# A change to a kernel

A Trainium2 kernel in raw Bass. Each change is traced through the code before it is run; then its result is given, and at the end why.

## The inputs

From the reference program:

~~~python
D_MODEL = 1024
BATCH = 1
SEQ = 256
DEPTH = 2
GRID_W = 64
CTX_LEN = 256
N_MIXERS = 3
N_MOD = 9
D_FF = 2816
MACARON_W = 0.5
NORM_EPS = 1e-6
NEG_INF = -1e9
DA_HEADS = 8
DA_HEAD_DIM = 64
DA_Q_BLOCK = 128
ROPE_BASE = 10000.0
ROPE_PAIRS = DA_HEAD_DIM // 4
NA_HEADS = 16
NA_HEAD_DIM = D_MODEL // NA_HEADS
NA_ROWS = 8
NA_COLS = 16
RW_HEAD = 64
RW_HEADS = D_MODEL // RW_HEAD
RW_DECAY_LORA = 64
RW_AAA_LORA = 64
RW_GATE_LORA = 160
RW_LN_EPS = 64e-5
RMS_EPS = 1e-6
Q_BLOCK = 128
MLA_HEADS = 4
MLA_NOPE = 64
MLA_ROPE = 32
MLA_V = 64
MLA_Q_LORA = 256
MLA_KV_LORA = 128
MLA_WIDTH = MLA_HEADS * MLA_V
ROPE_THETA = 10000.0
GDN_HEADS = 4
GDN_DK = 128
GDN_DV = 128
GDN_CONV = 4
GDN_CHUNK = 64
GDN_WIDTH = GDN_HEADS * GDN_DV
MOBA_HEADS = 4
MOBA_DH = 64
MOBA_BLOCK = 256
MOBA_TOPK = 3
MOBA_WIDTH = MOBA_HEADS * MOBA_DH
T5_BUCKETS = 32
T5_MAX_DIST = 2048
MIX_WIDTH = MLA_WIDTH + GDN_WIDTH + MOBA_WIDTH
IN_COLS = sum(IN_SIZES)
_drawn_inputs = setup_inputs
def setup_inputs(seed=0):
    out = dict(first_inputs(seed))
    for name, value in second_inputs(seed + 1).items():
        if name != "x":
            out[name + "_2"] = value
    return out
def setup_inputs(seed=0):
    import zlib
    import numpy as np
    out = dict(_drawn_inputs(seed))
    spreads = {}
    factors = {'da_subln_g': 3.15,
     'na_rpb': 5.884,
     'norm_w_2': 6.126,
     'mla_q_norm_2': 8.0,
     'mla_kv_norm_2': 8.0,
     'gdn_norm_w_2': 8.0,
     't5_table_2': 3.663,
     'final_norm_w_2': 2.808}
    for name, (base, spread) in spreads.items():
        noise = np.random.default_rng([zlib.crc32(name.encode()), seed]).standard_normal(out[name].shape)
        drawn = base * np.exp(spread * noise) if base else spread * noise
        out[name] = __import__('jax').numpy.asarray(drawn.astype(out[name].dtype))
    for name, factor in factors.items():
        out[name] = (out[name] * factor).astype(out[name].dtype)
    return out
~~~

## The kernel

This version passes the check below. Parts that the changes do not touch are left out, as marked.

~~~python
from contextlib import ExitStack, contextmanager
import numpy as np
import concourse.bass as bass
from concourse import mybir
F32 = mybir.dt.float32
ALU = mybir.AluOpType
ACT = mybir.ActivationFunctionType
AX = mybir.AxisListType
P = 128
D = 1024
DC = D // P
CTX, SEQ = 256, 256
T = CTX + SEQ
TT = T // P
LAYERS = 2
N_MOD = 9
F = 2816
FC = F // P
EPS = 1e-6
GRID_W = 64
ROWS = SEQ // GRID_W
NA_ROWS, NA_COLS = 8, 16
NA_H = 16
RPB_R, RPB_C = 2 * NA_ROWS - 1, 2 * NA_COLS - 1
SPAN = (ROWS - 1) * RPB_C + GRID_W
LAM_INIT = 0.2
NEG = -1e30
IN2 = 3752
MLA_H, NOPE, ROPE, MLA_QK = 4, 64, 32, 96
GH = 4
GN = GH * (SEQ // P)
LEVELS = 7
CONV = 4
TAB = 384
PAD = CONV - 1
CONST_COLS = {}
# ... lines 37 to 99 left out
CONSTS = _constants()
class Tally:
    def __init__(self):
        self.n, self.term = 0, None
    def up(self, k=1):
        self.n += k
        return self.now()
    def now(self):
        return self.n if self.term is None else self.term + self.n
class Banks(Tally):
    def __init__(self, first, count):
        super().__init__()
        self.first, self.count, self.turn = first, count, None
    def take(self):
        bank = self.first + self.n % self.count
        free = self.n // self.count
        if self.turn is not None:
            free = self.turn + free
        return bank, self.up(), free
@contextmanager
def repeat(eng, turns, *tallies):
    with eng.Fori(0, turns) as i:
        before = [t.n for t, _ in tallies]
        for t, per in tallies:
            t.term = i * per
            if isinstance(t, Banks):
                assert per % t.count == 0
                t.turn = i * (per // t.count)
        yield i
        for (t, per), b in zip(tallies, before):
            assert t.n - b == per, (t.n - b, per)
            t.term = None
            if isinstance(t, Banks):
                t.turn = None
            t.n = b + per * turns
def build(nc, A, out, const, tab_dram, dbg=None, stop=None):
    with ExitStack() as ctx:
        def sb(name, shape):
            return ctx.enter_context(nc.sbuf_tensor(name, shape, F32))
        def sem(name):
            return ctx.enter_context(nc.semaphore(name))
        psum = [ctx.enter_context(nc.psum_tensor(f"bank{b}", [P, 512], F32)) for b in range(8)]
        hT = sb("hT", [P, DC, T])
        uT = sb("uT", [P, DC, T])
        big = sb("big", [P, 24 * T])
        yT = sb("yT", [P, DC, T])
        wring = sb("wring", [P, 2, FC * P])
        cst = sb("cst", [P, CONSTS.shape[1]])
        vraw = sb("vraw", [P, 4, P])
        vec = sb("vec", [P, 4, P])
        sc = sb("sc", [P, DC, 2])
        mod = sb("mod", [P, LAYERS, N_MOD * DC, 2])
        coefA = sb("coefA", [P, 6, DC, 2])
        coefG = sb("coefG", [P, 6, DC, 2])
        lamv = sb("lamv", [P, 4 * 64])
        lams = sb("lams", [P, 8])
        stat = sb("stat", [P, 2, 32])
        diag = sb("diag", [P, T])
        sqsum = sb("sqsum", [P, T])
        rstd = sb("rstd", [P, T])
        half = sb("half", [P, 2, T])
        rawb = sb("rawb", [P, 2, NA_H, SPAN])
        maskb = sb("maskb", [P, 2, SEQ])
        prob = sb("prob", [P, 2, 2, T])
        probn = sb("probn", [P, 2, T])
        probT = sb("probT", [P, 2, TT, P])
        negm = sb("negm", [P, 2, 2, 2])
        rsum = sb("rsum", [P, 2, 2, 2])
        brev = sb("brev", [P, 5, SEQ])
        t5w = sb("t5w", [33, 5])
        tline = sb("tline", [5, TAB])
        wuq = sb("wuq", [P, LAYERS, 2, MLA_H * MLA_QK])
        wukv = sb("wukv", [P, LAYERS, 512])
        galog = sb("galog", [P, LAYERS, 2, GH])
        gs = sb("gs", [P, 16, GN])
        fin = yT
        def c(name):
            a, b = CONST_COLS[name]
            return cst[:, a:b]
        bigc = big[:, :].rearrange("p (c t) -> p c t", t=T)
        vtok = big[:, 16 * T:24 * T].rearrange("p (m n) -> p m n", n=D)
        adaw = big[:, :].rearrange("p (s k n) -> p s k n", s=3, k=DC)
        stage = yT[:, :, :].rearrange("p a b -> p (a b)").rearrange("p (m n) -> p m n", n=D)
        at = [0]
        def piece(store, n):
            at[0] += n
            return store[:, at[0] - n:at[0]]
        def three(ap, m):
            return ap.rearrange("p (m n) -> p m n", m=m)
        convin = three(piece(big, 12 * (SEQ + 4)), 12)
        gz = three(piece(big, 4 * SEQ), 4)
        mgate = three(piece(big, 2 * SEQ), 2)
        cgate = three(piece(big, 2 * SEQ), 2)
        attn0 = at[0]
        mbq = three(piece(big, 2 * SEQ), 2)
        mbk = three(piece(big, 2 * SEQ), 2)
        mbv = three(piece(big, 2 * SEQ), 2)
# ... lines 197 to 209 left out
        EG = three(piece(big, GH * P), GH)
# ... lines 211 to 214 left out
        at[0] = 0
        yflat = yT[:, :, :].rearrange("p a b -> p (a b)")
        Xm = three(piece(yflat, GN * P), GN)
        XT = three(piece(yflat, GN * P), GN)
        Ym = three(piece(yflat, GN * P), GN)
        LT = three(piece(yflat, GN * P), GN)
# ... lines 221 to 225 left out
        Um = three(piece(rflat, GN * P), GN)
        prt = prob[:, :, :, :].rearrange("p a b t -> p (a b t)")
        convt = prt[:, 0:2048]
        oraw = three(prt[:, 0:GH * SEQ], GH)
        def v_norm(l, g):
            return vec[:, 0, (l * 6 + g) * DC:(l * 6 + g + 1) * DC]
        V_C, V_CC, V_NW = 96, 104, 112
        V_FIN, V_SUB, V_Q, V_KV, V_GN = 72, 80, 81, 85, 87
        x_in = sem("x_in")
        const_in = sem("const_in")
        vec_in = sem("vec_in")
        misc_in = sem("misc_in")
        rawb_in = sem("rawb_in")
        ada_in = [sem(f"ada_in{s}") for s in range(3)]
        w_in = [sem(f"w_in{s}") for s in range(2)]
        line_out = sem("line_out")
        brev_in = sem("brev_in")
        out_done = sem("out_done")
        gemm_full = sem("gemm_full")
        gemm_free = [sem(f"gemm_free{b}") for b in range(4)]
        ada_done = sem("ada_done")
        small_full = sem("small_full")
        small_free = [sem(f"small_free{b}") for b in range(2)]
        pv_done = sem("pv_done")
        o_taken = sem("o_taken")
        vec_step = sem("vec_step")
        act_step = sem("act_step")
        pool_step = sem("pool_step")
        t5_set = sem("t5_set")
        h_ready = sem("h_ready")
        vec_ready = sem("vec_ready")
        sc_ready = sem("sc_ready")
        line_ready = sem("line_ready")
        sq_ready = sem("sq_ready")
        var_ready = sem("var_ready")
        root_ready = sem("root_ready")
        diag_ready = sem("diag_ready")
        n_ready = sem("n_ready")
        u_ready = sem("u_ready")
        silu_ready = sem("silu_ready")
        silu_used = sem("silu_used")
        g_ready = sem("g_ready")
        y_ready = sem("y_ready")
# ... lines 269 to 285 left out
        def da_items():
            for h in range(8):
                for t in range(TT):
                    nk = CTX if t < CTX // P else T
                    yield dict(
                        q=[bigc[64 * j:64 * j + 64, h, t * P:t * P + P] for j in range(2)],
                        k=[bigc[64 * j:64 * j + 64, 8 + h, 0:nk] for j in range(2)], nk=nk, scale=0.125,
                        v=[vtok[:, kt, h * P:h * P + P] for kt in range(nk // P)], rows=(0, P), cols=t * P)
        def na_items():
            for h in range(NA_H):
                r = 64 * (h % 2)
                for t in range(SEQ // P):
                    yield dict(
                        q=[bigc[r:r + 64, h // 2, CTX + t * P:CTX + t * P + P]], k=[bigc[r:r + 64, 8 + h // 2, :]],
                        nk=T, scale=1.0, na=(h, t),
                        v=[vtok[:, kt, h * 64:h * 64 + 64] for kt in range(TT)], rows=(r, r + 64), cols=t * P)
        def mla_items():
            for h in range(MLA_H):
                r = 64 * (h % 2)
                for t in range(2):
                    nk = (t + 1) * P
                    yield dict(q=[mq[0:MLA_QK, h, t * P:t * P + P]], k=[mk[0:MLA_QK, h, 0:nk]], nk=nk, scale=1.0,
                               bias=brev[:, 4, P * (1 - t):P * (1 - t) + nk],
                               v=[mv[:, kt, h * 64:h * 64 + 64] for kt in range(t + 1)], rows=(r, r + 64), cols=t * P)
        def moba_items():
            for h in range(4):
                r = 64 * (h % 2)
                for t in range(2):
                    nk = (t + 1) * P
                    yield dict(q=[mbq[r:r + 64, h // 2, t * P:t * P + P]], k=[mbk[r:r + 64, h // 2, 0:nk]], nk=nk,
                               scale=1.0, bias=brev[:, h, P * (1 - t):P * (1 - t) + nk],
                               v=[mbv[:, kt, h * 64:h * 64 + 64] for kt in range(t + 1)], rows=(r, r + 64),
                               cols=t * P)
        def item_base(counter, n):
            counter[0] += n
            return counter[0] - n
        HY = [(0, 256), (256, 160), (416, 256)] + [(672 + 256 * b, 256) for b in range(8)] + \
             [(2720, 264), (2984, 256), (3240, 256), (3496, 256)]
        STAGES = ["ada", "ffn00", "da", "ffn01", "ffn10", "na", "ffn11", "hy0", "hy1"]
        run = STAGES if stop is None else STAGES[:STAGES.index(stop) + 1]
        @block.sync
        def _(sp):
            sp.dma_start(cst[:, :], const).then_inc(const_in, 16)
            sp.dma_start(stage[:, 0:2, :], A["ctx"][0].rearrange("(m p) n -> p m n", p=P)).then_inc(x_in, 16)
            sp.dma_start(stage[:, 2:4, :], A["x"][0].rearrange("(m p) n -> p m n", p=P)).then_inc(x_in, 16)
            rows = [(0, 0, A["norm_g"].rearrange("l g (c p) -> (l g c) p", p=P)),
# ... lines 332 to 341 left out
                    (3, 0, A["gdn_conv_w_2"].rearrange("l j (c p) -> (l j c) p", p=P))]
            for tile, r, src in rows:
                sp.dma_start(vraw[r:r + src.shape[0], tile, :], src).then_inc(vec_in, 16)
            views = [A["ada_w"][l].rearrange("(k p) n -> p k n", p=P) for l in range(LAYERS)]
            done = Tally()
            for l in range(LAYERS):
                if l == 0:
                    for s in range(3):
                        sp.dma_start(adaw[:, s], views[0][:, :, s * 512:(s + 1) * 512]).then_inc(ada_in[s], 16)
                    sp.dma_start(lamv[:, :], A["da_lambda"][0].rearrange("(o a) b -> o (a b)", o=1).to_broadcast([P, 256])).then_inc(lam_in, 16)
                    sp.dma_start(t5w[0:32, 0:4], A["t5_table_2"]).then_inc(misc_in, 16)
                    for k in range(LAYERS):
                        sp.dma_start(wuq[:, k], A["mla_w_uq_2"][k].rearrange("(a p) n -> p a n", p=P)).then_inc(misc_in, 16)
                        sp.dma_start(wukv[:, k], A["mla_w_ukv_2"][k]).then_inc(misc_in, 16)
                        sp.dma_start(galog[:, k, 0], A["gdn_A_log_2"][k:k + 1, :].to_broadcast([P, GH])).then_inc(misc_in, 16)
                        sp.dma_start(galog[:, k, 1], A["gdn_dt_bias_2"][k:k + 1, :].to_broadcast([P, GH])).then_inc(misc_in, 16)
                    for t in range(2):
                        base = A["na_rpb"][0, 0, 0, 0:1]
                        for rr in range(2):
                            r = 2 * t + 1 - rr
                            src = bass.AP(tensor=base.tensor, offset=base.offset + (NA_ROWS - 1 - r) * RPB_C + NA_COLS - GRID_W,
                                          ap=[[1, GRID_W], [RPB_R * RPB_C, NA_H], [1, SPAN]])
                            sp.dma_start(rawb[64 * rr:64 * rr + 64, t], src).then_inc(rawb_in, 16)
                first = 1 if l == 0 else 0
                if l == 0:
                    done.n = 0
                with sp.Fori(first, 6) as i:
                    for s in range(3):
                        sp.wait_ge(ada_done, (i * 3 + (18 * l - 2 + s)))
                        sp.dma_start(adaw[:, s], views[l][:, :, bass.ds(i * 1536 + s * 512, 512)]).then_inc(ada_in[s], 16)
            gem = Tally()
            gem.up(DC)
            last = [0, 0]
            def blocks(n, per, load):
                for s in range(2):
                    if last[s]:
                        sp.wait_ge(gemm_full, last[s])
                    load(0, s, s)
                if n > 2:
                    base = gem.n
                    with sp.Fori(1, n // 2) as i:
                        for s in range(2):
                            sp.wait_ge(gemm_full, i * (2 * per) + (base + per * (s + 1) - 2 * per))
                            load(i, s, i * 2 + s)
                gem.up(n * per)
                last[0], last[1] = gem.n - per, gem.n
            def load_ffn(l, s_, T_):
                w1 = A["ffn_w_in"][l, s_].rearrange("(k p) n -> p k n", p=P)
                w2 = A["ffn_w_out"][l, s_].rearrange("(k p) n -> p k n", p=P)
                def up(i, s, b):
                    slot = wring[:, s, 0:DC * 2 * P].rearrange("p (k a n) -> p k a n", k=DC, a=2)
                    for a in range(2):
                        src = w1[:, :, bass.ds(b * P + a * F, P)] if not isinstance(b, int) else w1[:, :, b * P + a * F:b * P + a * F + P]
                        sp.dma_start(slot[:, :, a], src).then_inc(w_in[s], 16)
                def down(i, s, b):
                    slot = wring[:, s, :].rearrange("p (k n) -> p k n", k=FC)
                    for a in range(2):
                        r = slice(a * FC // 2, (a + 1) * FC // 2)
                        src = w2[:, r, bass.ds(b * P, P)] if not isinstance(b, int) else w2[:, r, b * P:b * P + P]
                        sp.dma_start(slot[:, r], src).then_inc(w_in[s], 16)
                blocks(FC, 2, up)
                blocks(DC, 1, down)
            def load_cols(view, width=256):
                def load(i, s, b):
                    slot = wring[:, s, 0:DC * width].rearrange("p (k n) -> p k n", k=DC)
                    for a in range(2):
                        r = slice(a * DC // 2, (a + 1) * DC // 2)
                        src = view[:, r, bass.ds(b * width, width)] if not isinstance(b, int) else view[:, r, b * width:(b + 1) * width]
                        sp.dma_start(slot[:, r], src).then_inc(w_in[s], 16)
                return load
            for st in run:
                if st == "ada":
                    sp.wait_ge(line_ready, 1)
                    sp.dma_start(tab_dram, tline[:, :]).then_inc(line_out, 16)
                    sp.wait_ge(line_out, 16)
                    src = bass.AP(tensor=tab_dram.tensor, offset=tab_dram.offset, ap=[[1, P], [TAB, 5], [1, SEQ]])
# ... lines 418 to 451 left out
            if dbg is not None:
                sp.wait_ge(out_ready, 2)
                sp.dma_start(dbg, hT[:, :, :]).then_inc(out_done, 16)
                sp.wait_ge(out_done, 16)
            if stop is None:
                sp.dma_start(out[0].rearrange("(m p) n -> p m n", p=P), stage[:, 0:2, :]).then_inc(out_done, 16)
                sp.wait_ge(out_done, 16)
        def rep(ap, m):
            return bass.AP(tensor=ap.tensor, offset=ap.offset, ap=[ap.ap[0], [0, m], ap.ap[1]])
        def wide(ap, m):
            return bass.AP(tensor=ap.tensor, offset=ap.offset, ap=[ap.ap[0], ap.ap[1], [0, m]])
        def shape_of(st):
            return (CTX, [1]) if st in ("ffn11", "na") else (0, [0, 1])
        SUB = {"ffn00": (0, 0), "da": (0, 1), "ffn01": (0, 2), "ffn10": (1, 0), "na": (1, 1), "ffn11": (1, 2)}
        ident, flip, ones, upto = c("ident"), c("flip"), c("ones"), c("upto")
        STEPS = MLA_QK ** -0.5
        @block.tensor
        def _(pe):
# ... lines 470 to 474 left out
            def bank(pool, frees):
                b, full, free = pool.take()
                if not (isinstance(free, int) and free == 0):
                    pe.wait_ge(frees[b - pool.first], free)
                return psum[b]
            def gbank():
                return bank(gemm, gemm_free)
            def sbank():
                return bank(small, small_free)
            def stats(groups, nt):
                o = sbank()
                for g, parts in enumerate(groups):
                    for t in range(nt):
                        for k, a in enumerate(parts):
                            ins = mm(o[:, g * nt + t:g * nt + t + 1], a[:, t * P:t * P + P], ones[:, 0:1],
                                     start=(k == 0), stop=(k == len(parts) - 1))
                ins.then_inc(small_full, 1)
            def spread(n):
                pe.wait_ge(diag_ready, tl["diag"].up())
                o = sbank()
                mm(o[:, 0:n], ones, diag[:, 0:n], start=True, stop=True).then_inc(small_full, 1)
            def prenorm(c0):
                o = sbank()
                for k in range(DC):
                    pe.wait_ge(sq_ready, tl["sq"].up())
                    ins = mm(o[:, 0:T - c0], ones, uT[:, k, c0:T], start=(k == 0), stop=(k == DC - 1))
                ins.then_inc(small_full, 1)
            def postnorm(c0):
                pe.wait_ge(sum_ready, tl["sum"].up())
                stats([[sqsum[:, c0:T]]], (T - c0) // P)
                spread(T - c0)
                tl["sq"].up(DC)
            def out_proj(src, c0, turns, nb, per, kc):
                with repeat(pe, turns, (gemm, nb * per), (w_t[0], 32 * nb // 2), (w_t[1], 32 * nb // 2)) as i:
                    for b in range(nb):
                        s = b % 2
                        pe.wait_ge(w_in[s], w_t[s].up(32))
                        w = wring[:, s, 0:kc * per * P].rearrange("p (k n) -> p k n", k=kc)
                        for j in range(per):
                            o = gbank()
                            for k in range(kc):
                                ins = mm(o[:, 0:T - c0], w[:, k, j * P:j * P + P], src[:, k, c0:T],
                                         start=(k == 0), stop=(k == kc - 1))
                            ins.then_inc(gemm_full, 1)
            def attention(items, ocount):
# ... lines 520 to 534 left out
                def turn(i, it):
                    pe.wait_ge(probn_ready, tl["probn"].up())
                    o = sbank()
                    for kt in range(it["nk"] // P):
                        ins = nc.tensor.transpose(o[:, kt * P:kt * P + P], probn[:, i % 2, kt * P:kt * P + P], ident)
                    ins.then_inc(small_full, 1)
                def values(i, it):
                    if i % 4 == 0:
                        b, full, free = opsum.take()
                        obank[0] = psum[b]
                        if opsum.n > 2:
                            pe.wait_ge(o_taken, opsum.n - 2)
                    pe.wait_ge(probT_ready, tl["probT"].up())
                    r0, r1 = it["rows"]
                    for kt, v in enumerate(it["v"]):
                        ins = mm(obank[0][r0:r1, it["cols"]:it["cols"] + P], v, probT[:, i % 2, kt, :],
                                 start=(kt == 0), stop=(kt == len(it["v"]) - 1))
                    ins.then_inc(pv_done, 1)
# ... lines 553 to 562 left out
            def hybrid(l):
                def step_v(k=1):
                    pe.wait_ge(v_hyb, tl["vh"].up(k))
                def step_a(k=1):
                    pe.wait_ge(a_act, tl["aa"].up(k))
# ... lines 568 to 600 left out
                for t in range(2):
                    ins = mm(o[:, 2 + t:3 + t], half[:, 1, t * P:t * P + P], ones[:, 0:1], start=True, stop=True)
                ins.then_inc(small_full, 1)
                spread(SEQ)
                spread(SEQ)
# ... lines 606 to 626 left out
                for p in range(2):
                    step_a()
                    o = sbank()
                    mm(o[0:MLA_QK, :], c("rot96")[0:MLA_QK, :], mq[0:MLA_QK, 2 * p:2 * p + 2, :],
                       start=True, stop=True).then_inc(small_full, 1)
                step_a(2)
                o = sbank()
                mm(o[0:MLA_QK, 0:SEQ], c("rot96")[0:MLA_QK, :], mk[0:MLA_QK, 0, :], start=True,
                   stop=True).then_inc(small_full, 1)
                step_v(5)
                if l == 0:
# ... lines 638 to 652 left out
                o = sbank()
                mm(o[:, 0:GN], upto, gs[:, 9, :], start=True, stop=True).then_inc(small_full, 1)
                for t in range(2):
                    o = gbank()
# ... lines 657 to 699 left out
                def tiles(f):
                    o = gbank()
                    for h in range(GH):
                        pairs = f(h)
                        for k, (a, b) in enumerate(pairs):
                            ins = mm(o[:, h * P:h * P + P], a, b, start=(k == 0), stop=(k == len(pairs) - 1))
                    ins.then_inc(gemm_full, 1)
# ... lines 707 to 728 left out
                            ins = mm(o[:, j * SEQ:j * SEQ + SEQ], w[:, k, j * P:j * P + P], yc[:, k, :],
                                     start=(k == 0), stop=(k == DC - 1))
                    ins.then_inc(gemm_full, 1)
            tl["g"].up(2)
            pe.wait_ge(const_in, 16)
            pe.wait_ge(vec_in, 16 * 12)
            o = sbank()
            for j, r in enumerate((128, 89, 72, 96)):
                ins = nc.tensor.transpose(o[:, j * P:j * P + r], vraw[0:r, j, :], ident[0:r, 0:r])
            ins.then_inc(small_full, 1)
            pe.wait_ge(x_in, 32)
            for k in range(DC):
                o = gbank()
                for t in range(TT):
                    ins = nc.tensor.transpose(o[:, t * P:t * P + P], stage[:, t, k * P:k * P + P], ident)
                ins.then_inc(gemm_full, 1)
            pe.wait_ge(misc_in, 16 * 9)
            pe.wait_ge(t5_set, 1)
            o = sbank()
            mm(o[0:5, 0:TAB], t5w[:, :], c("hot")[0:33, :], start=True, stop=True).then_inc(small_full, 1)
            pe.wait_ge(sc_ready, 1)
            for l in range(LAYERS):
                with pe.Fori(0, 6) as i:
                    for s in range(3):
                        pe.wait_ge(ada_in[s], i * 16 + (6 * l + 1) * 16)
                        for j in range(4):
                            for k in range(DC):
                                ins = mm(psum[7 - l][:, bass.ds(i * 24 + (s * 4 + j) * 2, 2)],
                                         adaw[:, s, k, j * P:j * P + P], sc[:, k, :], start=(k == 0), stop=(k == DC - 1))
                        ins.then_inc(ada_done, 1)
            for st in run:
                c0, streams = shape_of(st)
                if st.startswith("ffn"):
                    prenorm(c0)
                    u0 = tl["u"].n
                    tl["u"].up(DC * len(streams))
                    with repeat(pe, FC // 2, (gemm, 4), (w_t[0], 32), (w_t[1], 32)) as i:
                        for s in range(2):
                            pe.wait_ge(w_in[s], w_t[s].up(32))
                            w = wring[:, s, 0:DC * 2 * P].rearrange("p (k n) -> p k n", k=DC)
                            for a in range(2):
                                o = gbank()
                                for k in range(DC):
                                    if s == 0 and a == 0:
                                        pe.wait_ge(u_ready, u0 + len(streams) * (k + 1))
                                    ins = mm(o[:, 0:T - c0], w[:, k, a * P:a * P + P], uT[:, k, c0:T],
                                             start=(k == 0), stop=(k == DC - 1))
                                ins.then_inc(gemm_full, 1)
                    pe.wait_ge(g_ready, tl["g"].up(FC))
                    out_proj(bigc, c0, 2, 4, 1, FC)
                    postnorm(c0)
                elif st in ("da", "na"):
# ... lines 781 to 783 left out
                    for q0 in (c0, 0):
                        with repeat(pe, 2, (gemm, 4), (w_t[0], 32), (w_t[1], 32)) as i:
                            for s in range(2):
                                pe.wait_ge(w_in[s], w_t[s].up(32))
# ... lines 788 to 798 left out
                    with repeat(pe, 2, (gemm, 8), (w_t[0], 32), (w_t[1], 32), *more) as i:
                        for s in range(2):
                            pe.wait_ge(w_in[s], w_t[s].up(32))
                            w = wring[:, s, 0:DC * 256].rearrange("p (k n) -> p k n", k=DC)
                            for t in range(TT):
# ... lines 804 to 808 left out
                                if st == "da":
                                    o = sbank()
                                    mm(o[:, 0:SEQ], c("rot"), bigc[:, bass.ds(i * 8 + s * 4 + t, 1), CTX:T],
                                       start=True, stop=True).then_inc(small_full, 1)
                    pe.wait_ge(v_ready, tl["v"].up(16))
                    if st == "da":
# ... lines 815 to 837 left out
        def _(act):
# ... lines 839 to 841 left out
            def do(ins, *signals):
                ins.then_inc(act_step, 1)
                act.wait_ge(act_step, own.up())
                for s in signals:
                    act.sem_inc(s, 1)
            A_ = nc.scalar.activation
            def product(pool=None):
                pool = pool or gemm
                b, full, _ = pool.take()
                act.wait_ge(gemm_full if pool is gemm else small_full, full)
                return psum[b], (gemm_free if pool is gemm else small_free)[b - pool.first]
            def root(n):
                act.wait_ge(var_ready, tl["var"].up())
                do(A_(stat[:, 0, 0:n], stat[:, 0, 0:n], ACT.Sqrt), root_ready)
            def root_wide(streams):
                for s in streams:
                    act.wait_ge(var_ready, tl["var"].up())
                    r = rstd[:, s * CTX:s * CTX + SEQ]
                    do(A_(r, r, ACT.Sqrt), root_ready)
            def squares(c0):
                for k in range(DC):
                    act.wait_ge(h_ready, tl["h"].up())
                    do(A_(uT[:, k, c0:T], hT[:, k, c0:T], ACT.Square), sq_ready)
            def shift(l, sub, streams):
                for k in range(DC):
                    for s in streams:
                        act.wait_ge(n_ready, tl["n"].up())
                        u = uT[:, k, s * CTX:s * CTX + SEQ]
                        do(A_(u, u, ACT.Identity, bias=mod[:, l, 3 * sub * DC + k, s:s + 1]), u_ready)
            def outputs(c0, turns, per):
                with repeat(act, turns, (gemm, per), (own, 2 * per)) as i:
                    for j in range(per):
                        o, free = product()
                        k = bass.ds(i * per + j, 1)
                        do(A_(yT[:, k, c0:T], o[:, 0:T - c0].rearrange("p (a n) -> p a n", a=1), ACT.Copy))
                        do(A_(uT[:, k, c0:T], o[:, 0:T - c0].rearrange("p (a n) -> p a n", a=1), ACT.Square),
                           free, sq_ready)
            def attention(items):
                items = list(items)
                def exps(i, it):
                    act.wait_ge(negm_ready, tl["negm"].up())
                    if i >= 2:
                        act.wait_ge(probn_ready, tl["probn"].now() + i - 1)
                    for j in range(len(it["q"])):
                        o, free = product()
                        do(A_(prob[:, i % 2, j, 0:it["nk"]], o[:, 0:it["nk"]], ACT.Exp, bias=negm[:, i % 2, 1, j:j + 1],
                              scale=it["scale"], accum_out=rsum[:, i % 2, 0, j:j + 1]), free)
                    act.sem_inc(exp_ready, 1)
                def turned(i, it):
                    o, free = product(small)
                    if i >= 2:
                        act.wait_ge(pv_done, tl["pv"].now() + i - 1)
                    nk = it["nk"]
                    do(A_(probT[:, i % 2, 0:nk // P, :], o[:, 0:nk].rearrange("p (a n) -> p a n", n=P), ACT.Copy),
                       free, probT_ready)
# ... lines 897 to 903 left out
            def skip_small(n):
                small.up(n)
            def hybrid(l):
                def step_v(k=1):
                    act.wait_ge(v_hyb, tl["vh"].up(k))
                squares(CTX)
                root_wide([1])
# ... lines 911 to 979 left out
                for t in range(2):
                    o, free = product()
                    do(A_(LT[:, 4 * t:4 * t + 4, :], o[:, :].rearrange("p (a n) -> p a n", n=P), ACT.Copy), free, a_act)
                for m in range(1, LEVELS):
                    step_v()
                    for t in range(2):
                        o, free = product()
                        do(A_(Ym[:, 4 * t:4 * t + 4, :], o[:, :].rearrange("p (a n) -> p a n", n=P), ACT.Copy),
                           free, a_act)
                    gemm.up(2 if m == LEVELS - 1 else 4)
                step_v()
                def keep(dst):
                    o, free = product()
                    do(A_(dst, o[:, :].rearrange("p (a n) -> p a n", n=P), ACT.Copy), free, a_act)
                keep(Um[:, 0:4, :])
                keep(S1)
                keep(oraw[:, :, 0:P])
                gemm.up()
                step_v()
                keep(Um[:, 4:8, :])
                o, free = product()
                do(A_(oraw[:, :, P:2 * P], o[:, :].rearrange("p (a n) -> p a n", n=P), ACT.Copy), free)
                do(A_(uT[:, 0:4, 0:SEQ], oraw, ACT.Square), a_act)
                root(8)
                small.up(3)
                step_v()
                gemm.up(4)
            tl["g"].up()
            act.wait_ge(vec_ready, 1)
            do(A_(sc[:, :, 0], vec[:, 0, V_CC:V_CC + DC], ACT.Silu))
            do(A_(sc[:, :, 1], vec[:, 0, V_C:V_C + DC], ACT.Silu), sc_ready)
            small.up(2)
            gemm.up(DC)
            act.wait_ge(lam_exp, 1)
            do(A_(lams[:, 2:4], lams[:, 0:2], ACT.Exp), lam_exp)
            for st in run:
                c0, streams = shape_of(st)
                if st in SUB:
                    l, sub = SUB[st]
                    squares(0 if st == "na" else c0)
                    root_wide([0, 1] if st == "na" else streams)
                    small.up()
                    shift(l, sub, [0, 1] if st == "na" else streams)
                if st.startswith("ffn"):
                    with repeat(act, FC // 2, (gemm, 4), (own, 2), (tl["g"], 2)) as i:
                        for s in range(2):
                            o, _ = product()
                            act.wait_ge(g_ready, tl["g"].now())
                            tl["g"].up()
                            do(A_(half[:, s, 0:T - c0], o[:, 0:T - c0], ACT.Silu), silu_ready)
                            gemm.up()
                    outputs(c0, 2, 4)
                    root((T - c0) // P)
                    small.up(2)
                elif st in ("da", "na"):
                    for which, q0 in enumerate((c0, 0)):
                        with repeat(act, 2, (gemm, 4), (own, 4)) as i:
                            for j in range(4):
                                o, free = product()
                                do(A_(bigc[:, bass.ds(i * 4 + (8 * which + j), 1), q0:T],
                                      o[:, 0:T - q0].rearrange("p (a n) -> p a n", a=1), ACT.Copy,
                                      scale=0.125 if st == "na" and which == 0 else 1.0), free, qkv_ready)
                    gemm.up(16)
# ... lines 1043 to 1045 left out
                    if st == "da":
                        for h in range(8):
                            act.wait_ge(o_ready, h + 1)
                            do(A_(uT[:, h, :], bigc[:, h, :], ACT.Square), sq_ready)
                        root(8 * TT)
# ... lines 1051 to 1066 left out
        def _(dve):
# ... lines 1068 to 1070 left out
            V = nc.vector
            def do(ins, *signals):
                ins.then_inc(vec_step, 1)
                dve.wait_ge(vec_step, own.up())
                for s in signals:
                    dve.sem_inc(s, 1)
            def product(pool=None):
                pool = pool or gemm
                b, full, _ = pool.take()
                dve.wait_ge(gemm_full if pool is gemm else small_full, full)
                return psum[b], (gemm_free if pool is gemm else small_free)[b - pool.first]
            def norm_stats(n, means):
                o, free = product(small)
                for a, b, inv, eps in means:
                    do(V.tensor_scalar(stat[:, 0, a:b], o[:, a:b], inv, eps, ALU.mult, ALU.add))
                dve.sem_inc(free, 1)
                dve.sem_inc(var_ready, 1)
                dve.wait_ge(root_ready, tl["root"].up())
                do(V.reciprocal(stat[:, 1, 0:n], stat[:, 0, 0:n]))
            def spread(a, nt):
                do(V.tensor_tensor(diag[:, 0:nt * P].rearrange("p (a n) -> p a n", n=P), rep(ident, nt),
                                   wide(stat[:, 1, a:a + nt], P), ALU.mult), diag_ready)
                return product(small)
            def stt(out_, in0, scalar, in1, op0=ALU.mult, op1=ALU.mult):
                return V.scalar_tensor_tensor(out=out_, in0=in0, scalar=scalar, in1=in1, op0=op0, op1=op1)
            def stream_norm(c0, streams):
                o, free = product(small)
                for s in streams:
                    a = s * CTX
                    do(V.tensor_scalar(rstd[:, a:a + SEQ], o[:, a - c0:a - c0 + SEQ], 1.0 / D, EPS, ALU.mult, ALU.add),
                       var_ready)
                dve.sem_inc(free, 1)
                for s in streams:
                    dve.wait_ge(root_ready, tl["root"].up())
                    r = rstd[:, s * CTX:s * CTX + SEQ]
                    do(V.reciprocal(r, r))
            def prenorm(i6, c0, streams):
                stream_norm(c0, streams)
                for k in range(DC):
                    for s in streams:
                        a = s * CTX
                        do(stt(uT[:, k, a:a + SEQ], hT[:, k, a:a + SEQ], coefA[:, i6, k, s:s + 1],
                               rstd[:, a:a + SEQ]), n_ready)
            def residual(i6, c0, streams):
# ... lines 1115 to 1131 left out
                dve.sem_inc(free, 1)
            def attention(items, take):
                items = list(items)
                def table(i, it):
                    h, t = it["na"]
                    if i >= 2:
                        dve.wait_ge(gemm_full, gemm.n)
                    m = maskb[:, t, :].rearrange("p (r n) -> p r n", r=ROWS)
                    raw = rawb[:, t, h, 0:1]
                    raw = bass.AP(tensor=raw.tensor, offset=raw.offset, ap=[raw.ap[0], [RPB_C, ROWS], [1, GRID_W]])
                    do(V.tensor_tensor(m, raw, rep(c("win"), ROWS), ALU.mult))
                    do(V.tensor_tensor(m, m, rep(c("notwin"), ROWS), ALU.add), bias_ready)
                def peak(i, it):
                    for j in range(len(it["q"])):
                        o, _ = product()
                        do(V.reduce_max(negm[:, i % 2, 0, j:j + 1], o[:, 0:it["nk"]], AX.X))
                    n = len(it["q"])
                    do(V.tensor_scalar(negm[:, i % 2, 1, 0:n], negm[:, i % 2, 0, 0:n], -it["scale"], None, ALU.mult),
                       negm_ready)
                def normalise(i, it):
# ... lines 1152 to 1154 left out
                    if i >= 2:
                        dve.wait_ge(small_full, small.n + i - 1)
                    if n == 2:
                        do(V.tensor_scalar(lams[:, 5:6], rsum[:, b, 1, 1:2], lams[:, 4:5], None, ALU.mult))
# ... lines 1159 to 1164 left out
                def output(i):
                    if i % 4 == 3:
                        dve.wait_ge(pv_done, tl["pv"].now() + i + 1)
                        take(i // 4, psum[6 + obank[0] % 2])
                        obank[0] += 1
# ... lines 1170 to 1185 left out
            def hybrid(l):
                def step_a(k=1):
                    dve.wait_ge(a_act, tl["aa"].up(k))
# ... lines 1189 to 1235 left out
                do(V.tensor_tensor(mk[64:96, :, :], rep(half[64:96, 0, 0:SEQ], 4), rep(half[64:96, 1, 0:SEQ], 4),
                                   ALU.add), v_hyb)
                def take(k, o):
                    gate = (mgate if k < 2 else cgate)[:, k % 2, :]
                    do(V.tensor_tensor(yc[:, (0, 1, 6, 7)[k], :], o[:, 0:SEQ], gate, ALU.mult), o_taken)
# ... lines 1241 to 1259 left out
                def g2(j):
                    return gs[:, j, :].rearrange("p (a n) -> p a n", a=2)
# ... lines 1262 to 1308 left out
                def level(m):
                    a = CONST_COLS["lowT"][0] + m * P
                    return rep(cst[:, a:a + P], GN)
# ... lines 1312 to 1335 left out
                for p in range(2):
                    r, free = spread(4 * p, 4)
                    x = oraw[:, 2 * p:2 * p + 2, :]
                    do(stt(x, x, vec[:, 1, V_GN + l:V_GN + l + 1], r[:, :].rearrange("p (a n) -> p a n", a=2)), free)
                    do(V.tensor_tensor(yc[:, 2 + 2 * p:4 + 2 * p, :], x, gz[:, 2 * p:2 * p + 2, :], ALU.mult))
                dve.sem_inc(v_hyb, 1)
                for b in range(4):
                    o, free = product()
                    x = hT[:, 2 * b:2 * b + 2, CTX:T]
                    do(V.tensor_tensor(x, x, o[:, :].rearrange("p (a n) -> p a n", a=2), ALU.add), free, h_ready,
                       h_ready)
            dve.sem_inc(g_ready, 2)
            do(V.memset(t5w[0:32, 4:5], 0.0))
            do(V.memset(t5w[32:33, :], 1.0), t5_set)
            o, free = product(small)
            for j, r in enumerate((128, 89, 72, 96)):
                do(V.tensor_copy(vec[:, j, 0:r], o[:, j * P:j * P + r]))
            dve.sem_inc(free, 1)
            dve.sem_inc(vec_ready, 1)
            for k in range(DC):
                o, free = product()
                do(V.tensor_copy(hT[:, k, :], o[:, :]), free, h_ready)
            o, free = product(small)
            do(V.tensor_copy(tline[:, :], o[0:5, 0:TAB]), free, line_ready)
            dve.wait_ge(lam_in, 16)
            for j in range(2):
                do(V.tensor_tensor_reduce(half[:, 0, 0:64], lamv[:, 128 * j:128 * j + 64],
                                          lamv[:, 128 * j + 64:128 * j + 128], 1.0, 0.0, ALU.mult, ALU.add,
                                          lams[:, j:j + 1]))
            dve.sem_inc(lam_exp, 1)
            dve.wait_ge(lam_exp, 2)
            do(V.tensor_tensor(lams[:, 4:5], lams[:, 3:4], lams[:, 2:3], ALU.subtract))
            do(V.tensor_scalar(lams[:, 4:5], lams[:, 4:5], -LAM_INIT, None, ALU.add))
            do(V.tensor_scalar(lams[:, 6:7], vec[:, 1, V_SUB:V_SUB + 1], 1.0 - LAM_INIT, None, ALU.mult))
            for l in range(LAYERS):
                dve.wait_ge(ada_done, 18 * (l + 1))
                do(V.tensor_tensor(mod[:, l], psum[7 - l][:, 0:2 * N_MOD * DC].rearrange("p (a n) -> p a n", n=2),
                                   wide(vec[:, 1 + l, 0:N_MOD * DC], 2), ALU.add))
                for sub in range(3):
                    i6 = 3 * l + sub
                    m = mod[:, l]
                    do(stt(coefA[:, i6], m[:, (3 * sub + 1) * DC:(3 * sub + 2) * DC, :], 1.0, wide(v_norm(l, 2 * sub), 2),
                           ALU.add, ALU.mult))
                    do(stt(coefG[:, i6], m[:, (3 * sub + 2) * DC:(3 * sub + 3) * DC, :], 1.0 if sub == 1 else 0.5,
                           wide(v_norm(l, 2 * sub + 1), 2)))
            for st in run:
                c0, streams = shape_of(st)
                if st in SUB:
                    l, sub = SUB[st]
                    both = st == "na"
                    prenorm(3 * l + sub, 0 if both else c0, [0, 1] if both else streams)
                    tl["sq"].up(DC)
                if st.startswith("ffn"):
                    with repeat(dve, FC // 2, (gemm, 4), (own, 2), (tl["silu"], 2)) as i:
                        for s in range(2):
                            _, free_a = product()
                            o, free_b = product()
                            dve.wait_ge(silu_ready, tl["silu"].up())
                            do(V.tensor_tensor(bigc[:, bass.ds(i * 2 + s, 1), c0:T],
                                               half[:, s:s + 1, 0:T - c0],
                                               o[:, 0:T - c0].rearrange("p (a n) -> p a n", a=1), ALU.mult),
                               free_a, free_b, g_ready)
                    gemm.up(8)
                    residual(3 * l + sub, c0, streams)
                elif st in ("da", "na"):
                    gemm.up(16)
                    more = [(small, 8)] if st == "da" else []
                    with repeat(dve, 2, (gemm, 8), (own, 8 + (24 if st == "da" else 0)), *more) as i:
                        for s in range(2):
                            for t in range(TT):
                                o, free = product()
                                do(V.tensor_copy(vtok[:, t, bass.ds(i * 512 + s * 256, 256)], o[:, 0:256]), free, v_ready)
                                if st == "da":
                                    o, free = product(small)
# ... lines 1410 to 1414 left out
                    if st == "da":
                        def take(k, o):
                            do(V.tensor_copy(bigc[:, k, :], o[:, :]), o_taken, o_ready)
                    else:
                        dve.wait_ge(rawb_in, 16 * 4)
                        def take(k, o):
                            do(V.tensor_copy(bigc[:, k, CTX:T], o[:, 0:SEQ]), o_taken, on_ready)
                    attention(da_items() if st == "da" else na_items(), take)
                    if st == "da":
                        tl["sq"].up(8)
# ... lines 1425 to 1432 left out
            if stop is None:
                stream_norm(CTX, [1])
                for k in range(DC):
                    do(stt(uT[:, k, CTX:T], hT[:, k, CTX:T], vec[:, 1, V_FIN + k:V_FIN + k + 1], rstd[:, CTX:T]))
                dve.sem_inc(v_hyb, 1)
            else:
                dve.sem_inc(out_ready, 1)
INS = ["x", "c", "ctx", "c_ctx", "ada_w", "ada_b", "norm_g", "ffn_w_in", "ffn_w_out", "da_w_in", "da_w_out",
       "da_lambda", "da_subln_g", "na_w_in", "na_w_out", "na_rpb", "norm_w_2", "w_in_2", "mla_q_norm_2",
       "mla_w_uq_2", "mla_kv_norm_2", "mla_w_ukv_2", "gdn_conv_w_2", "gdn_A_log_2", "gdn_dt_bias_2",
       "gdn_norm_w_2", "w_out_2", "t5_table_2", "final_norm_w_2"]
def kernel(**inputs):
    import concourse.bacc as bacc
    from concourse.bass_utils import run_bass_kernel_spmd
    nc = bacc.Bacc("TRN2", target_bir_lowering=False, num_devices=1)
    arrays, A = {}, {}
    for name in INS:
        a = np.ascontiguousarray(inputs[name])
        arrays[f"in_{name}"] = a
        A[name] = nc.dram_tensor(f"in_{name}", a.shape, F32, kind="ExternalInput").ap()
    arrays["in_constants"] = CONSTS
    const = nc.dram_tensor("in_constants", CONSTS.shape, F32, kind="ExternalInput").ap()
    tab = nc.dram_tensor("distance_lines", (5, TAB), F32).ap()
    out = nc.dram_tensor("out_rows", (1, SEQ, D), F32, kind="ExternalOutput").ap()
    build(nc, A, out, const, tab)
    r = run_bass_kernel_spmd(nc, [arrays], core_ids=[0])
    return r.results[0]["out_rows"]
~~~

## The check

Each version is built for the chip and then run in the instruction-level simulator with its race detector on. The run must end, and the outputs must be finite and agree with the reference within bounds. A version can fail by a data race, a semaphore race, a deadlock, NaN or inf, wrong values, a read of memory that it has not written, or a refusal by the build. The simulator fills memory that was never written with NaN and refuses most reads of bytes that still belong to an earlier tile.

## Change 1, to the kernel above

~~~diff
--- before.py
+++ after.py
@@ -132,7 +132,7 @@
             if isinstance(t, Banks):
                 t.turn = None
             t.n = b + per * turns
-def build(nc, A, out, const, tab_dram, dbg=None, stop=None):
+def build(nc, A, out, const, tab_dram, rows_dram, dbg=None, stop=None):
     with ExitStack() as ctx:
         def sb(name, shape):
             return ctx.enter_context(nc.sbuf_tensor(name, shape, F32))
@@ -172,7 +172,7 @@
         wukv = sb("wukv", [P, LAYERS, 512])
         galog = sb("galog", [P, LAYERS, 2, GH])
         gs = sb("gs", [P, 16, GN])
-        fin = yT
+        modraw = probn[0:N_MOD * DC, 0, :].rearrange("p (l s n) -> p l s n", l=LAYERS, s=2)
         def c(name):
             a, b = CONST_COLS[name]
             return cst[:, a:b]
@@ -244,6 +244,9 @@
         gemm_full = sem("gemm_full")
         gemm_free = [sem(f"gemm_free{b}") for b in range(4)]
         ada_done = sem("ada_done")
+        ada_free = sem("ada_free")
+        rows_out = [sem(f"rows_out{b}") for b in range(2)]
+        mod_in = sem("mod_in")
         small_full = sem("small_full")
         small_free = [sem(f"small_free{b}") for b in range(2)]
         pv_done = sem("pv_done")
@@ -369,6 +372,10 @@
                     for s in range(3):
                         sp.wait_ge(ada_done, (i * 3 + (18 * l - 2 + s)))
                         sp.dma_start(adaw[:, s], views[l][:, :, bass.ds(i * 1536 + s * 512, 512)]).then_inc(ada_in[s], 16)
+            for b in range(2):
+                sp.wait_ge(rows_out[b], 16 + 16 * 9 * LAYERS)
+            for l in range(LAYERS):
+                sp.dma_start(modraw[:, l], rows_dram[l].rearrange("s (c n) -> c s n", n=P)).then_inc(mod_in, 16)
             gem = Tally()
             gem.up(DC)
             last = [0, 0]
@@ -747,15 +754,26 @@
             o = sbank()
             mm(o[0:5, 0:TAB], t5w[:, :], c("hot")[0:33, :], start=True, stop=True).then_inc(small_full, 1)
             pe.wait_ge(sc_ready, 1)
+            abank = Banks(6, 2)
             for l in range(LAYERS):
-                with pe.Fori(0, 6) as i:
-                    for s in range(3):
-                        pe.wait_ge(ada_in[s], i * 16 + (6 * l + 1) * 16)
-                        for j in range(4):
-                            for k in range(DC):
-                                ins = mm(psum[7 - l][:, bass.ds(i * 24 + (s * 4 + j) * 2, 2)],
-                                         adaw[:, s, k, j * P:j * P + P], sc[:, k, :], start=(k == 0), stop=(k == DC - 1))
+                with repeat(pe, 3, (abank, 6)) as i:
+                    for b in range(6):
+                        s = b % 3
+                        pe.wait_ge(ada_in[s], i * 32 + (6 * l + b // 3 + 1) * 16)
+                        bank_no, full, _ = abank.take()
+                        pe.wait_ge(ada_free, full)
+                        for k in range(DC):
+                            ins = mm(psum[bank_no][0:2, :], sc[:, k, :], adaw[:, s, k, :],
+                                     start=(k == 0), stop=(k == DC - 1))
                         ins.then_inc(ada_done, 1)
+            pe.wait_ge(mod_in, 32)
+            o = sbank()
+            for l in range(LAYERS):
+                for s in range(2):
+                    a = (2 * l + s) * N_MOD * DC
+                    ins = nc.tensor.transpose(o[:, a:a + N_MOD * DC], modraw[:, l, s, :],
+                                              ident[0:N_MOD * DC, 0:N_MOD * DC])
+            ins.then_inc(small_full, 1)
             for st in run:
                 c0, streams = shape_of(st)
                 if st.startswith("ffn"):
@@ -1012,6 +1030,22 @@
             gemm.up(DC)
             act.wait_ge(lam_exp, 1)
             do(A_(lams[:, 2:4], lams[:, 0:2], ACT.Exp), lam_exp)
+            act.sem_inc(ada_free, 2)
+            for b in range(2):
+                act.sem_inc(rows_out[b], 16)
+            abank, out_rows = Banks(6, 2), Tally()
+            for l in range(LAYERS):
+                with repeat(act, 3, (abank, 6), (own, 6), (out_rows, 48)) as i:
+                    for b in range(6):
+                        bank_no, full, _ = abank.take()
+                        act.wait_ge(ada_done, full)
+                        if b % 2 == 0:
+                            out_rows.up(16)
+                        act.wait_ge(rows_out[b % 2], out_rows.now())
+                        do(A_(half[0:2, b % 2, :], psum[bank_no][0:2, :], ACT.Copy), ada_free)
+                        act.dma_start(rows_dram[l][:, bass.ds(i * 3072 + b * 512, 512)],
+                                      half[0:2, b % 2, :]).then_inc(rows_out[b % 2], 16)
+            small.up()
             for st in run:
                 c0, streams = shape_of(st)
                 if st in SUB:
@@ -1367,10 +1401,11 @@
             do(V.tensor_tensor(lams[:, 4:5], lams[:, 3:4], lams[:, 2:3], ALU.subtract))
             do(V.tensor_scalar(lams[:, 4:5], lams[:, 4:5], -LAM_INIT, None, ALU.add))
             do(V.tensor_scalar(lams[:, 6:7], vec[:, 1, V_SUB:V_SUB + 1], 1.0 - LAM_INIT, None, ALU.mult))
+            o, free = product(small)
             for l in range(LAYERS):
-                dve.wait_ge(ada_done, 18 * (l + 1))
-                do(V.tensor_tensor(mod[:, l], psum[7 - l][:, 0:2 * N_MOD * DC].rearrange("p (a n) -> p a n", n=2),
-                                   wide(vec[:, 1 + l, 0:N_MOD * DC], 2), ALU.add))
+                a = 2 * l * N_MOD * DC
+                do(V.tensor_tensor(mod[:, l], o[:, a:a + 2 * N_MOD * DC].rearrange("p (s c) -> p c s", s=2),
+                                   wide(vec[:, 1 + l, 0:N_MOD * DC], 2), ALU.add), *([free] if l == LAYERS - 1 else []))
                 for sub in range(3):
                     i6 = 3 * l + sub
                     m = mod[:, l]
@@ -1454,6 +1489,7 @@
     const = nc.dram_tensor("in_constants", CONSTS.shape, F32, kind="ExternalInput").ap()
     tab = nc.dram_tensor("distance_lines", (5, TAB), F32).ap()
     out = nc.dram_tensor("out_rows", (1, SEQ, D), F32, kind="ExternalOutput").ap()
-    build(nc, A, out, const, tab)
+    rows = nc.dram_tensor("adaln_rows", (LAYERS, 2, N_MOD * D), F32).ap()
+    build(nc, A, out, const, tab, rows)
     r = run_bass_kernel_spmd(nc, [arrays], core_ids=[0])
     return r.results[0]["out_rows"]
~~~

### Trace

1. The hunks, in order.
- `build` gains `rows_dram`.
- `fin = yT` goes; `modraw`, a view of `probn[0:72, 0, :]` as [72, 2, 2, 128], comes.
- New semaphores: `ada_free`, `rows_out[0..1]`, `mod_in`.
- SP: after the `adaw` loads it waits on both `rows_out`, then makes two DMAs from `rows_dram` to `modraw` (`mod_in`).
- PE: the ada product is turned round (`sc` stationary, `adaw` moving), out to partitions 0:2 of banks 6/7 alternately; then four transposes into one small bank.
- ACT: seeds `ada_free` and `rows_out`, copies each bank to `half[0:2, b % 2, :]`, sends it to DRAM; `small.up()`.
- DVE: `wait_ge(ada_done, 18 * (l + 1))` is replaced by `product(small)`; the small bank is read with a (s c) layout.
- `kernel` adds DRAM tensor (2, 2, 9216).

2. `fin`: no printed line reads it; the output goes through `stage`. The left-out lines cannot be inspected for it, so nothing is concluded from them. `modraw`: `probn` is [128, 2, 512], and 512 = 2*2*128, so the split is exact.

3. PE slabs. Slab m = 18l + 6i + b. The wait on `ada_in[s]` is `i * 32 + (6 * l + b // 3 + 1) * 16`. At l=0, i=0: b=0 gives 16, b=3 gives 32. At i=1, b=4 (s=1): 32+32 = 64, the fourth load of slot 1 (m=10, 10//3+1 = 4). At l=1, i=2, b=5: 64+(6+1+1)*16 = 192, the twelfth load. SP reloads after `i * 3 + (18 * l - 2 + s)`: for m=3 that is 1, for m=18 it is 16, for m=35 it is 33, always m-2, the completion of slab m-3. One increment still leaves per slab, because `then_inc(ada_done, 1)` stands in the b loop.

4. Bank hand-over. `repeat(pe, 3, (abank, 6))` sets the term to 6i, and 6 % 2 = 0. `take` gives full = m+1 and bank 6 + m%2; after layer 0, `t.n = 0 + 18`, so layer 1 begins at 19 and bank 6. PE waits `ada_free >= m+1`. ACT puts in 2, then 1 per copy. For m=2 the need is 3, which is the copy of m=0 from the same bank; for m=35 it is 36 = 2+34, the copy of slab 33. All increments come from ACT in sequence, so no other increment can meet the wait. ACT waits `ada_done >= m+1` before its read. A PE write and an ACT read never share a bank at once.

5. The matmul operands. The old call put a [128,128] weight first with a [128,2] second into [128,2], which fixes the argument order as stationary, moving. The new one has `sc[:, k, :]` [128,2] and `adaw[:, s, k, :]` [128,512], into [2,512]. That is 512 fp32 columns, exactly one bank, the limit the Trainium skill's PSUM page gives. `start=(k == 0)` opens each bank's group and only one group is open in it. Legal.

6. ACT to DRAM. `half` is [128, 2, 512]; the copy is [2,512] to [2,512]. Does the DMA read after the copy? `do` waits on `act_step` before `sem_inc` and before the `dma_start`, so the copy is complete. `own` gains 6 per turn, as declared.
`out_rows`: b=0 rises to 16, b=2 to 32, b=4 to 48, plus 48i. At i=0, b=0 and b=1 wait for 16, met by the seeds. At b=2 the wait for 32 on `rows_out[0]` needs the whole DMA of b=0, so `half[:, 0]` is not overwritten under it. At l=1, i=2, b=5: 144+96+48 = 288 = 16 + 17*16, the seventeenth earlier DMA of that parity. Only one DMA per semaphore is in flight.

7. The seed on a DMA semaphore. The Trainium skill's DMA page says of a DMA semaphore to dedicate one, 0 at first DMA use, and to wait for multiples of 16. Here `act.sem_inc(rows_out[b], 16)` makes it 16 first. Does that let a wait pass early? The seed is 16 and precedes the first DMA on the same engine through the wait for 16; each later target is 16 plus whole DMAs, so partial counts (a two-partition DMA jumps by 14 at once) never reach the next target. The arithmetic holds; a residual doubt remains only over an outright ban in the builder, which no printed line shows.

8. Was `half` still in use? DVE's `tensor_tensor_reduce` writes `half[:, 0, 0:64]`, each completed by `do`, before `dve.sem_inc(lam_exp, 1)`. ACT's `act.wait_ge(lam_exp, 1)` precedes the loop. Closed. The next writer is Silu in ffn00; it follows `gemm_full` from PE, which follows `mod_in`, which follows SP's waits on all row DMAs.

9. SP's read-back. Each `rows_out` gets 18 DMAs: 16 + 288 = 304, and SP waits `16 + 16 * 9 * LAYERS` = 304. So all DRAM rows have landed. Columns written: `i * 3072 + b * 512` = 512 times the slab within the layer; the last ends at 6144+2560+512 = 9216. The read `"s (c n) -> c s n"` is [72,2,128], equal to `modraw[:, l]`. Two DMAs add 32 to `mod_in`, and PE waits for 32, the total, so partial sums do no harm.

10. Can SP's early wait close a cycle? SP now stands at `rows_out` before `line_ready` and the FFN weights. ACT's loop needs `lam_exp` (DVE, after `lam_in`, issued early by SP), and PE's slabs. PE needs `sc_ready` (ACT earlier), `misc_in` (SP earlier), `t5_set`, and `adaw` loads, all issued before SP's new wait. Nothing in that chain needs `w_in` or `brev`. ACT's `squares` come after its loop, and PE asks for `sq_ready` only after its own. No cycle.

11. The small bank. PE's third take has n=2: first small bank, free = 1, met by DVE's release after `vec`. Transposes write columns a = 0, 72, 144, 216, the last ending at 288, each [72,128] with `ident[0:72, 0:72]`. `probn` rows 0:72 are all written by then. ACT's count goes 2 to 3 by `small.up()`, DVE's by `product(small)`: all three engines agree. Does an odd start break a loop? In `repeat` with (small, 8), take n=7 gives the second bank and free = 3, the three earlier uses of that bank; each turn adds 4. The formula holds for odd n. The left-out parts of `attention` and `hybrid` are not inspected.

12. DVE. The old column was chunk*2+s; the new is (2l+s)*72+c. `a = 2 * l * 72` is 0 or 144, and `"p (s c) -> p c s"` yields [128,72,2], matching `mod[:, l]`. Chunk c, lane n is ada column 128c+n, as before; s=0 is `V_CC` and s=1 is `V_C` as before. One PSUM input only. `free` goes out with l=1, after both reads.

13. The removed wait on `ada_done` also kept DVE from writing `big` over `adaw`. `small_full >= 3` now stands there; PE's transposes follow every slab, and matmuls complete in program order by the TensorE page. Banks 6/7 are next written in attention, after ACT's reads through the same `mod_in` chain. The later writers of `probn` follow PE's transposes through `small_full`.

14. No certain fault was found. The riskiest access is ACT's reuse of `half[0:2, b % 2, :]` under its own DMA, closed by `act.wait_ge(rows_out[b % 2], out_rows.now())`. What remains is the pre-seeded DMA semaphore and unseen uses of `fin`. A pass is expected.

Verdict before the run: it passes the check (chance of passing: 87 in 100).

### Result

The version passed the check.

## Why change 1 passed

A near version failed with a semaphore race:

~~~text
SemaphoreRace: Activation (I-5412) waits for semaphore $120 rows_out >= 48, which can be met by Activation (I-5389) (incremented it to 48) and also by Activation (I-5405) (incremented it to 64): on hardware the wait may pass after either.
~~~

From that version to this one:

~~~diff
--- before.py
+++ after.py
@@ -246,5 +246,5 @@
         ada_done = sem("ada_done")
         ada_free = sem("ada_free")
-        rows_out = sem("rows_out")
+        rows_out = [sem(f"rows_out{b}") for b in range(2)]
         mod_in = sem("mod_in")
         small_full = sem("small_full")
@@ -373,5 +373,6 @@
                         sp.wait_ge(ada_done, (i * 3 + (18 * l - 2 + s)))
                         sp.dma_start(adaw[:, s], views[l][:, :, bass.ds(i * 1536 + s * 512, 512)]).then_inc(ada_in[s], 16)
-            sp.wait_ge(rows_out, 32 + 16 * 18 * LAYERS)
+            for b in range(2):
+                sp.wait_ge(rows_out[b], 16 + 16 * 9 * LAYERS)
             for l in range(LAYERS):
                 sp.dma_start(modraw[:, l], rows_dram[l].rearrange("s (c n) -> c s n", n=P)).then_inc(mod_in, 16)
@@ -1031,15 +1032,18 @@
             do(A_(lams[:, 2:4], lams[:, 0:2], ACT.Exp), lam_exp)
             act.sem_inc(ada_free, 2)
-            act.sem_inc(rows_out, 32)
+            for b in range(2):
+                act.sem_inc(rows_out[b], 16)
             abank, out_rows = Banks(6, 2), Tally()
             for l in range(LAYERS):
-                with repeat(act, 3, (abank, 6), (own, 6), (out_rows, 96)) as i:
+                with repeat(act, 3, (abank, 6), (own, 6), (out_rows, 48)) as i:
                     for b in range(6):
                         bank_no, full, _ = abank.take()
                         act.wait_ge(ada_done, full)
-                        act.wait_ge(rows_out, out_rows.up(16))
+                        if b % 2 == 0:
+                            out_rows.up(16)
+                        act.wait_ge(rows_out[b % 2], out_rows.now())
                         do(A_(half[0:2, b % 2, :], psum[bank_no][0:2, :], ACT.Copy), ada_free)
                         act.dma_start(rows_dram[l][:, bass.ds(i * 3072 + b * 512, 512)],
-                                      half[0:2, b % 2, :]).then_inc(rows_out, 16)
+                                      half[0:2, b % 2, :]).then_inc(rows_out[b % 2], 16)
             small.up()
             for st in run:
~~~

The change could most easily break where ACT reuses `half[0:2, b % 2, :]` while the row DMA from that half may still read it. In the near version both halves' DMAs incremented one `rows_out`. At b=2 of the first turn the wait is 48: seed 32 plus one DMA, meant to be slab 0's. Slab 1's DMA is also in flight and adds 16 to the same semaphore.

The message says the wait for 48 can be met by the increment to 48 and also by the one to 64; likely these are the DMAs of slabs 0 and 1. The half could then be overwritten under an unfinished DMA.

The message gives the deciding rule. The Trainium skill's DMA page agrees: two in-flight DMAs sharing a semaphore can fill each other's count, so each in-flight slot needs its own.

Here `act.wait_ge(rows_out[b % 2], out_rows.now())` waits on that half's own semaphore. At b=2 it needs 32 = 16 + 16, and only slab 0's DMA can add the second 16, because slab 2's DMA is issued after the wait. The last wait, 288 = 16 + 17*16, works the same way. SP waits for 304 on each semaphore, the full total, before reading back.

The trace in hindsight. Step 6 decided it: it ran `out_rows` to 288 and found one DMA in flight per semaphore, which is what the near version lacked. Recounted: 192 for the last `ada_in` wait, 36 for the last `ada_free` wait, 304 for SP, 9216 columns, and 288 columns in the small bank all hold.

Step 7's doubt about the seed is settled for the build and simulator. The page's rule of 0 at first DMA use remains not run on a chip. Steps 11 and 13 leaned partly on left-out lines: the small bank's definition and the writers of `probn`. Step 2 left `fin` open; the pass settles that no build-time use remains.

To carry over. When a double-buffered store waits on DMA completions before refilling a buffer, check that each buffer has its own semaphore, or that no other in-flight DMA can supply the awaited count.
